# A change to a kernel

A Trainium2 kernel in Tile for eight cores. Each change is traced through the code before it is run; then its result is given, and at the end why.

## The inputs

From the reference program:

~~~python
D_MODEL = 1024
BATCH = 1
SEQ = 512
DEPTH = 1
RET_HEADS = 4
RET_DK = 64
RET_DV = 128
RET_CHUNK = 128
NSA_HEADS = 8
NSA_GROUPS = 2
NSA_HPG = NSA_HEADS // NSA_GROUPS
NSA_DH = 64
CMP_LEN = 32
CMP_STRIDE = 16
CMP_HIDDEN = 128
SLC_LEN = 64
SLC_TOPK = 16
WIN = 512
NSA_QB = 64
D_FF = ((8 * D_MODEL + 3 * 256 - 1) // (3 * 256)) * 256
ROPE_THETA = 10000.0
EPS = 1e-6
NEG = -1e30
FORCE = 1e6
IN_SIZES = (RET_HEADS * RET_DK, RET_HEADS * RET_DK, RET_HEADS * RET_DV, RET_HEADS * RET_DV,
            NSA_HEADS * NSA_DH,
            NSA_GROUPS * NSA_DH, NSA_GROUPS * NSA_DH,
            NSA_GROUPS * NSA_DH, NSA_GROUPS * NSA_DH,
            NSA_GROUPS * NSA_DH, NSA_GROUPS * NSA_DH,
            3 * NSA_HEADS)
IN_COLS = sum(IN_SIZES)
IN_SPLITS = tuple(int(v) for v in np.cumsum(IN_SIZES)[:-1])
MIX_WIDTH = RET_HEADS * RET_DV + NSA_HEADS * NSA_DH
kernel_name = 'hybrid_retention_nsa_block'
_drawn_inputs = setup_float32
def setup_float32(seed: int = 0) -> dict:
    key = jax.random.key(0)
    k = jax.random.split(key, 20)
    def nrm(kk, shape, s):
        return jax.random.normal(kk, shape, jnp.float32) * s
    L, D, DH = DEPTH, D_MODEL, NSA_DH
    return {
        'x': nrm(k[0], (BATCH, SEQ, D), 1.0),
        'c': nrm(k[1], (BATCH, D), 1.0),
        'ln_mix_g': 1.0 + nrm(k[2], (L, D), 0.02),
        'ln_ffn_g': 1.0 + nrm(k[3], (L, D), 0.02),
        'w_ada': nrm(k[4], (L, D, 6 * D), 0.5 * D ** -0.5),
        'b_ada': nrm(k[5], (L, 6 * D), 0.01),
        'w_in': nrm(k[6], (L, D, IN_COLS), D ** -0.5),
        'cmp_pe_k': nrm(k[7], (L, CMP_LEN, DH), 0.02),
        'cmp_w1_k': nrm(k[8], (L, CMP_LEN * DH, CMP_HIDDEN), (CMP_LEN * DH) ** -0.5),
        'cmp_w2_k': nrm(k[9], (L, CMP_HIDDEN, DH), CMP_HIDDEN ** -0.5),
        'cmp_pe_v': nrm(k[10], (L, CMP_LEN, DH), 0.02),
        'cmp_w1_v': nrm(k[11], (L, CMP_LEN * DH, CMP_HIDDEN), (CMP_LEN * DH) ** -0.5),
        'cmp_w2_v': nrm(k[12], (L, CMP_HIDDEN, DH), CMP_HIDDEN ** -0.5),
        'w_out': nrm(k[13], (L, MIX_WIDTH, D), MIX_WIDTH ** -0.5),
        'w_ff_gate': nrm(k[14], (L, D, D_FF), D ** -0.5),
        'w_ff_up': nrm(k[15], (L, D, D_FF), D ** -0.5),
        'w_ff_down': nrm(k[16], (L, D_FF, D), D_FF ** -0.5),
        'ln_final_g': 1.0 + nrm(k[17], (D,), 0.02),
    }
def setup_float32(seed=0):
    import zlib
    import numpy as np
    out = dict(_drawn_inputs(seed))
    spreads = {}
    factors = {'ln_mix_g': 8.0,
     'ln_ffn_g': 8.0,
     'b_ada': 5.059,
     'cmp_pe_k': 8.0,
     'cmp_w1_k': 4.308,
     'cmp_w2_k': 4.128,
     'cmp_pe_v': 51.091,
     'ln_final_g': 8.009}
    for name, (base, spread) in spreads.items():
        noise = np.random.default_rng([zlib.crc32(name.encode()), seed]).standard_normal(out[name].shape)
        drawn = base * np.exp(spread * noise) if base else spread * noise
        out[name] = jnp.asarray(drawn.astype(out[name].dtype))
    for name, factor in factors.items():
        out[name] = (out[name] * factor).astype(out[name].dtype)
    return out
def setup_inputs():
    return {k: jnp.asarray(v).astype(jnp.bfloat16) for k, v in setup_float32(0).items()}
~~~

## The kernel

This version passes the check below.

~~~python
import contextlib
import numpy as np
import ml_dtypes
from concourse import bass, mybir
from concourse.kernels.custom_comms.operand import DstId, remote_transfer
from concourse.libnrt import PhysicalAddress, get_dma_mask_from_physical, logical_to_physical_core_id
F32 = mybir.dt.float32
BF = mybir.dt.bfloat16
F16 = mybir.dt.float16
ACT = mybir.ActivationFunctionType
ALU = mybir.AluOpType
AX = mybir.AxisListType
G = [list(range(8))]
EPS = 1e-6
S, D, NT = 512, 1024, 4
NEG = -1e30
def input_shard_spec():
    allax = ("core_a", "core_b", "hbm")
    return {
        "x": (None, allax, None),
        "c": (None, allax),
        "w_ada": (None, allax, None),
        "w_ff_gate": (None, None, allax),
        "w_ff_up": (None, None, allax),
        "w_ff_down": (None, allax, None),
    }
def _quad_writes(lg, parity):
    first = lg - lg % 4
    src = logical_to_physical_core_id(lg, parity, trn_type="TRN2")
    taken, writes = 0, []
    for member in range(first, first + 4):
        dst = logical_to_physical_core_id(member, parity, trn_type="TRN2")
        free = get_dma_mask_from_physical(src, dst) & ~taken
        mask = sum(1 << e for e in [e for e in range(16) if free >> e & 1][:4])
        taken |= mask
        writes.append((PhysicalAddress.from_phys(dst), mask))
    return writes
def _root_write(lg, parity):
    src, dst = [logical_to_physical_core_id(c, parity, trn_type="TRN2") for c in (lg, lg - lg % 8)]
    return PhysicalAddress.from_phys(dst), get_dma_mask_from_physical(src, dst)
def _tables():
    bf = ml_dtypes.bfloat16
    inv = 10000.0 ** (-np.arange(32) / 32.0)
    d = np.arange(128) % 32
    ang = np.arange(S)[None, :] * inv[d][:, None]
    cang = (np.arange(32) * 16 + 31)[None, :] * inv[d][:, None]
    P = np.zeros((128, 128))
    for o in range(128):
        if o % 64 < 32:
            P[o + 32, o] = -1.0
        else:
            P[o - 32, o] = 1.0
    eye = np.eye(128)
    idup = np.zeros((128, 128))
    pdup = np.zeros((128, 128))
    for hlf in range(2):
        idup[0:64, 64 * hlf:64 * hlf + 64] = eye[0:64, 0:64]
        pdup[0:64, 64 * hlf:64 * hlf + 64] = P[0:64, 0:64]
    f16 = np.concatenate([eye, P, idup, pdup, np.cos(cang), np.sin(cang),
                          np.cos(ang), np.sin(ang)], 1).astype(np.float16)
    i = np.arange(128)
    mqk = np.where(i[None, :] <= i[:, None], 0.0, NEG)
    t = (np.arange(NT)[None, :] * 128 + i[:, None])
    ce = np.arange(32) * 16 + 31
    cm = np.where((ce[None, None, :] <= t[:, :, None]) & (np.arange(32) < 31), 0.0, NEG).reshape(128, 128)
    cmT = np.full((128, S), 0.0)
    cmT[:32] = np.where((ce[:, None] <= np.arange(S)[None, :]) & (np.arange(32) < 31)[:, None], 0.0, NEG)
    valid = (t >= 31).astype(np.float64)
    two = (i[:, None] % 64 == i[None, :] % 64).astype(np.float64)
    b16 = np.concatenate([eye, two, mqk, mqk.T, cm, cmT, valid], 1).astype(bf)
    lg = np.log(1.0 - 2.0 ** (-5.0 - np.arange(4)))
    dec = np.zeros((8, 128, 256), np.float16)
    for r in range(8):
        qt = (np.arange(8)[:, None] * 64 + 32 * (r % 2) + np.arange(32)[None, :]).reshape(-1)
        dd = qt[None, :] - i[:, None]
        dec[r] = np.where(dd >= 0, np.exp(lg[r // 2] * np.maximum(dd, 0)), 0.0)
    return f16, b16, dec
def kernel(tc, ins, outs):
    nc = tc.nc
    f16t, b16t, dect = _tables()
    cf = nc.inline_tensor(f16t, name="cf16")
    cb = nc.inline_tensor(b16t, name="cb16")
    cd = nc.inline_tensor(dect, name="cdec")
    rl = np.zeros((3, 128, 2), np.float32)
    rl[:, :, 1] = 1.0
    rl[1] = (1.0, 0.0)
    crole = nc.inline_tensor(rl, name="crole")
    mm = nc.tensor.matmul
    act, vec, pool, sync = nc.scalar, nc.vector, nc.gpsimd, nc.sync
    ts, tt, stt = vec.tensor_scalar, vec.tensor_tensor, vec.scalar_tensor_tensor
    with tc.tile_pool(name="sb", bufs=1) as sb, tc.tile_pool(name="wk", bufs=2) as wk, \
            tc.psum_pool(name="pso", bufs=1) as pso, tc.psum_pool(name="ps", bufs=7) as psp, contextlib.ExitStack() as stack, tc.manual_schedule():
        def ps(shape, dt=F32):
            return psp.tile(shape, dt, name="b", tag="b")
        def sbt(shape, dt, name):
            return sb.tile(shape, dt, name=name)
        dsts = {}
        for n, shape, dt in (("ev0", [128, 8, 16], F32), ("eHt0", [128, 8, 320], F16), ("eHt1", [128, 8, 192], F16), ("eD", [128, 4, S], F16),
                             ("eC", [128, 8, 64], F32), ("eR", [128, 8, 32], BF), ("eN", [128, 8, 64], BF), ("ev16", [128, 8, 32], F32), ("eS", [128, 8, 64], F32),
                             ("eH0", [128, 8, 128], BF), ("eH1", [128, 8, 384], BF),
                             ("eF0", [128, 8, 192], BF), ("eF1", [128, 8, 192], BF), ("eF2", [128, 8, 128], BF),
                             ("eO00", [64, 8, 256], BF), ("eO01", [64, 8, 256], BF), ("eO10", [64, 8, 256], BF), ("eO11", [64, 8, 256], BF)):
            dsts[n] = sbt(shape, dt, n)
        for n in ("eO00", "eO01", "eO10", "eO11"):
            pool.memset(dsts[n][:], 0.0)
        cc = stack.enter_context(tc.collective(replica_groups=G, shared_outs=[t[:] for t in dsts.values()], sems=len(dsts)))
        sem = dict(zip(dsts, cc.sems))
        def gather(n, src, pat="R p f -> S p R f", kind="repeat"):
            inc = cc.remote_dma_broadcast_einops(dsts[n][:], src, remote_sem=sem[n], **{kind: pat})
            cc.wait_inc(sem[n], inc, acquire=[dsts[n][:]])
        def quad_gather(n, src):
            dst = dsts[n]
            for arm in tc.SwitchCoreId([mybir.EngineType.Pool]):
                lg = arm.logical % 128
                cc.remote_dma_fused([
                    remote_transfer(dst_ids=[DstId(rid=pa.rid, pnc=pa.pnc)], dma_engine_mask=mask,
                                    remote_sem=sem[n].sem, src=src, dst=dst[:, lg % 4])
                    for pa, mask in _quad_writes(lg, arm.node_id_4 & 1)])
            cc.wait_inc(sem[n], 16, acquire=[dst[:]])
        def send_root(pieces):
            total = sum(bin(_root_write(lg, 0)[1]).count("1") for lg in range(8))
            for arm in tc.SwitchCoreId([mybir.EngineType.Pool]):
                lg = arm.logical % 128
                pa, mask = _root_write(lg, arm.node_id_4 & 1)
                for n, src in pieces:
                    cc.remote_dma_fused([remote_transfer(dst_ids=[DstId(rid=pa.rid, pnc=pa.pnc)], dma_engine_mask=mask,
                                                         remote_sem=sem[n].sem, src=src, dst=dsts[n][:, lg % 8])])
                if lg % 8 == 0:
                    for n, _ in pieces:
                        cc.wait_inc(sem[n], total, acquire=[dsts[n][:]])
        def bc(ap, n=64):
            return ap.unsqueeze(2).broadcast_to([128, ap.shape[1], n])
        wada = sbt([128, 6144], BF, "wada")
        cv = sbt([128, 1], BF, "cv")
        xo = sbt([64, D], BF, "xo")
        cfs = sbt([128, 576], F16, "cfs")
        cos = sbt([128, 1024], F16, "cos")
        vr = sbt([64, 128], BF, "vr")
        cbs = sbt([128, 1156], BF, "cbs")
        wadav = ins["w_ada"][0]
        act.dma_start(out=xo[:], in_=ins["x"][0])
        sync.dma_start(out=wada[:, 0:2048], in_=wadav[:, 0:2048])
        pid = sync.partition_id()
        vpid = vec.partition_id()
        act.dma_start(out=cv[:], in_=ins["c"][0].rearrange("(p o) -> p o", o=1))
        act.dma_start(out=cbs[:, 0:256], in_=cb[:, 0:256])
        act.dma_start(out=vr[0:48, :], in_=ins["b_ada"][0].rearrange("(k p) -> k p", p=128))
        act.dma_start(out=cfs[:], in_=cf[:, 0:576])
        act.dma_start(out=vr[48:56, :], in_=ins["ln_mix_g"][0].rearrange("(k p) -> k p", p=128))
        act.dma_start(out=vr[56:64, :], in_=ins["ln_ffn_g"][0].rearrange("(k p) -> k p", p=128))
        act.preload_act_table_set("natural_log_exp_and_others")
        gr, i4, i3, rh = pid // 4, pid % 4, (pid % 4) % 3, pid // 2
        vi4, vg4 = vpid % 4, (vpid // 4) * 4
        win = ins["w_in"][0].rearrange("(k p) c -> p k c", p=128)
        def lw(dst, off, n):
            sync.dma_start(out=dst, in_=win[:, :, bass.ds(off, n)])
        wD = sbt([128, 8, 128], BF, "wD")
        wA = sbt([128, 8, 128], BF, "wA")
        w1 = sbt([128, 8, 128], BF, "w1")
        pe = sbt([8, 128], BF, "pe")
        vf = sbt([8, 128], BF, "vf")
        role = sbt([128, 2], F32, "role")
        lw(wD[:, :, 0:64], gr * 64 + i3 * 128 + ((i3 + 1) // 2) * 128 + 2048, 64)
        lw(wD[:, :, 64:128], gr * 64 + i3 * 128 + ((i3 + 1) // 2) * 256 + 2176, 64)
        sync.dma_start(out=cos[:], in_=cf[:, 576:1600])
        sync.dma_start(out=role[:], in_=crole[bass.ds(i3, 1)].rearrange("o p c -> (o p) c"))
        lw(wA[:, :, 0:64], pid * 64 + 1536, 64)
        lw(wA[:, :, 64:128], rh * 64 + 256, 64)
        al, lo, hi = slice(0, 128), slice(0, 64), slice(64, 128)
        idf, Pf, idd, Pd = cfs[:, 0:128], cfs[:, 128:256], cfs[:, 256:384], cfs[:, 384:512]
        ccos, csin = cfs[:, 512:544], cfs[:, 544:576]
        idb, two, mqk, mkq = cbs[:, 0:128], cbs[:, 128:256], cbs[:, 256:384], cbs[:, 384:512]
        cmq, cmk, valid = cbs[:, 512:640], cbs[0:32, 640:1152], cbs[:, 1152:1156]
        ones = sbt([128, 128], BF, "ones")
        vec.memset(ones[:], 1.0)
        epsc = sbt([128, 1], F32, "epsc")
        vec.memset(epsc[:], EPS)
        vaug = sbt([128, NT, 2, 65], F16, "vaug")
        pool.memset(vaug[:], 1.0)
        kraw = sbt([64, 32], F16, "kraw")
        vc = sbt([32, 65], BF, "vc")
        pool.memset(kraw[:], 0.0)
        pool.memset(vc[:], 0.0)
        pool.memset(vc[:, 64:65], 1.0)
        def rstd(out, ms, n, part=128):
            act.activation(out, ms, ACT.Ln, scale=1.0 / n, bias=epsc[0:part])
            act.activation(out, out, ACT.Exp, scale=-0.5)
        pw = pso.tile([128, 8, 64], F32, name="pw", tag="o")
        wsrc = sbt([128, 512], BF, "wsrc")
        pool.memset(wsrc[:], 0.0)
        def warm(n, dst):
            for _ in range(n):
                mm(dst.rearrange("p k t -> p (k t)") if len(dst.shape) == 3 else dst, lhsT=wsrc[:, 0:128], rhs=wsrc[:], start=True, stop=True)
        cc_ = sbt([128, 1], F32, "cc_")
        ce = sbt([128, 1], F32, "ce")
        csl = sbt([128, 1], F16, "csl")
        ss2 = sbt([64, 2], F32, "ss2")
        rs = sbt([64, 1], F32, "rs")
        junk = sbt([64, D], BF, "junk")
        act.activation(junk[:, 0:512], xo[:, 0:512], ACT.Square, accum_out=ss2[:, 0:1])
        stt(out=junk[:, 512:1024], in0=xo[:, 512:1024], scalar=1.0, in1=xo[:, 512:1024], op0=ALU.mult, op1=ALU.mult, accum_out=ss2[:, 1:2])
        ts(out=cc_[:], in0=cv[:], scalar1=-40.0, scalar2=None, op0=ALU.max)
        tt(out=rs[:], in0=ss2[:, 0:1], in1=ss2[:, 1:2], op=ALU.add)
        act.activation(ce[:], cc_[:], ACT.Exp, scale=-1.0)
        rstd(rs[:], rs[:], D, 64)
        ts(out=ce[:], in0=ce[:], scalar1=1.0, scalar2=None, op0=ALU.add)
        vec.reciprocal(out=ce[:], in_=ce[:])
        tt(out=csl[:], in0=ce[:], in1=cc_[:], op=ALU.mult)
        md = sbt([128, 48], F32, "md")
        vT = sbt([128, 64], F32, "vT")
        bT8 = sbt([128, 48], F32, "bT8")
        def mod_part(lo_, hi_):
            n = hi_ - lo_
            mp = ps([128, n])
            for c in range(lo_, hi_):
                mm(mp[:, c - lo_:c - lo_ + 1], lhsT=wada[:, c * 128:c * 128 + 128], rhs=csl[:], start=True, stop=True)
            return mp
        def mod_send(mp, lo_, hi_):
            mo = sbt([128, hi_ - lo_], F32, f"mo{lo_}")
            tt(out=mo[:], in0=mp[:], in1=bT8[:, lo_:hi_], op=ALU.add)
            gather(f"ev{lo_}", mo[:])
        def mod_done(lo_, hi_):
            vec.tensor_reduce(out=md[:, lo_:hi_], in_=dsts[f"ev{lo_}"][:].rearrange("p r c -> p c r"), axis=AX.X, op=ALU.add)
        pv = ps([128, 64], BF)
        nc.tensor.transpose(pv[:], vr[:], idb[0:64, 0:64])
        act.activation(vT[:], pv[:], ACT.Copy)
        xn = sbt([64, D], F16, "xn")
        ts(out=xn[:], in0=xo[:], scalar1=rs[:], scalar2=None, op0=ALU.mult)
        mp1 = mod_part(0, 16)
        ts(out=bT8[:], in0=vT[:, 0:48], scalar1=0.125, scalar2=None, op0=ALU.mult)
        mod_send(mp1, 0, 16)
        pt = ps([128, 8, 64], F16)
        for k in range(8):
            nc.tensor.transpose(pt[:, k], xn[:, k * 128:k * 128 + 128], idf[0:64, 0:64])
        xnT = sbt([128, 8, 64], F16, "xnT")
        act.copy(xnT[:], pt[:])
        px = ps([128, 8, 64], BF)
        for k in range(8):
            nc.tensor.transpose(px[:, k], xo[:, k * 128:k * 128 + 128], idb[0:64, 0:64])
        xT = sbt([128, 8, 64], F32, "xT")
        act.copy(xT[:], px[:])
        ppid = nc.tensor.partition_id()
        warm(11, pw[:])
        mod_done(0, 16)
        a1 = sbt([128, 8], F32, "a1")
        stt(out=a1[:], in0=md[:, 8:16], scalar=1.0, in1=vT[:, 48:56], op0=ALU.add, op1=ALU.mult)
        hO = [sbt([128, 5, 64], F16, "hO0"), sbt([128, 3, 64], F16, "hO1")]
        for k in range(5):
            ts(out=hO[0][:, k], in0=xnT[:, k], scalar1=a1[:, k:k + 1], scalar2=md[:, k:k + 1], op0=ALU.mult, op1=ALU.add)
        for k in range(5, 8):
            act.activation(hO[1][:, k - 5], xnT[:, k], ACT.Identity, bias=md[:, k:k + 1], scale=a1[:, k:k + 1])
        eHt = [dsts["eHt0"], dsts["eHt1"]]
        for i in range(2):
            gather(f"eHt{i}", hO[i][:].rearrange("p k t -> p (k t)"))
        wB = sbt([128, 8, 64], BF, "wB")
        wV = sbt([128, 8, 152], BF, "wV")
        wR = sbt([128, 8, 128], BF, "wR")
        dec = sbt([128, 256], F16, "dec")
        w2 = sbt([128, 2, 64], BF, "w2")
        wo = sbt([128, 8, D], BF, "wo")
        vec.tensor_copy(out=wB[0:1, 0, 0:1], in_=hO[1][0:1, 2, 0:1])
        lw(wB[:, :, :], rh * 64, 64)
        lw(wV[:, :, 0:128], rh * 128 + 512, 128)
        sync.dma_start(out=wV[:, :, 128:152], in_=win[:, :, 2816:2840])
        lw(wR[:], rh * 128 + 1024, 128)
        sync.dma_start(out=dec[:], in_=cd[bass.ds(pid, 1)].rearrange("o p q -> (o p) q"))
        for i, n in enumerate(("k", "v")):
            sync.dma_start(out=w1[64 * i:64 * i + 64], in_=ins["cmp_w1_" + n][0][bass.ds(i4 * 512, 512)].rearrange("(l d) h -> d l h", d=64))
        for i, n in enumerate(("k", "v")):
            sync.dma_start(out=pe[:, 64 * i:64 * i + 64], in_=ins["cmp_pe_" + n][0][bass.ds(i4 * 8, 8)])
            sync.dma_start(out=w2[:, i], in_=ins["cmp_w2_" + n][0])
        sync.dma_start(out=cbs[:, 256:1156], in_=cb[:, 256:1156])
        sync.dma_start(out=vf[:], in_=ins["ln_final_g"].rearrange("(k p) -> k p", p=128))
        rot = sbt([128, 1024], F16, "rot")
        ts(out=rot[:, 0:512], in0=cos[:, 0:512], scalar1=role[:, 0:1], scalar2=role[:, 1:2], op0=ALU.mult, op1=ALU.add)
        ts(out=rot[:, 512:1024], in0=cos[:, 512:1024], scalar1=role[:, 0:1], scalar2=None, op0=ALU.mult)
        def hk(k):
            return eHt[k // 5][:, :, (k % 5) * 64:(k % 5) * 64 + 64]
        jh = vpid % 2
        pjh = ppid % 2
        def hkh(k):
            return eHt[k // 5][:, :, bass.ds(pjh * 32 + (k % 5) * 64, 32)]
        def proj(w, out, rhs, ks=range(8)):
            for k in ks:
                mm(out, lhsT=w[:, k, :], rhs=rhs(k), start=k == 0, stop=k == 7)
        def muls(p, sl, n, c, s, name):
            raw = sbt([128, n], F16, name + "r")
            t1 = sbt([128, n], F16, name + "1")
            t2 = sbt([128, n], F16, name + "2")
            act.copy(raw[sl], p)
            rv_ = raw[sl]
            t1v, t2v = t1[sl], t2[sl]
            if len(c.shape) == 3:
                rv_, t1v, t2v = [z.rearrange("p (r i) -> p r i", i=32) for z in (rv_, t1v, t2v)]
            tt(out=t1v, in0=rv_, in1=c, op=ALU.mult)
            tt(out=t2v, in0=rv_, in1=s, op=ALU.mult)
            return t1, t2
        vproj_ps = {}
        def vproj(q2):
            p = ps([128, 2, 152])
            vproj_ps[q2] = p
            for qq in range(2):
                q = 2 * q2 + qq
                for k in range(8):
                    for s_ in range(2):
                        mm(p[64 * s_:64 * s_ + 64, qq], lhsT=hk(k)[:, 2 * q + s_], rhs=wV[:, k], start=k == 0, stop=k == 7)
        def vevac(q2):
            p = vproj_ps[q2]
            vec.tensor_copy(out=rv[:, 2 * q2:2 * q2 + 2], in_=p[:, :, 0:128])
            gv = p[:, :, 128:152].rearrange("p q (b h) -> p q b h", b=3)[:, :, :, bass.ds(vpid, 1)].rearrange("p q b o -> p q (b o)")
            ts(out=den[:, 2 * q2:2 * q2 + 2], in0=gv, scalar1=-40.0, scalar2=None, op0=ALU.max)
        rv = sbt([128, NT, 128], BF, "rv")
        den = sbt([128, NT, 3], F32, "den")
        kR = sbt([128, S], F16, "kR")
        qR = sbt([128, 256], F16, "qR")
        qd = sbt([128, S], F16, "qd")
        mD = sbt([128, S], F16, "mD")
        eD = dsts["eD"]
        pD, pA = ps([128, S]), ps([128, S])
        proj(wD, pD[:], hk, range(5))
        proj(wA, pA[:], hk, range(5))
        proj(wD, pD[:], hk, range(5, 8))
        dr = sbt([128, S], F16, "dr")
        d1 = sbt([128, S], F16, "d1")
        d2 = sbt([128, S], F16, "d2")
        act.copy(dr[:], pD[:])
        tt(out=d1[:], in0=pD[:], in1=rot[:, 0:512], op=ALU.mult)
        tt(out=d2[:], in0=dr[:], in1=rot[:, 512:1024], op=ALU.mult)
        proj(wA, pA[:], hk, range(5, 8))
        pDr = ps([128, S])
        mm(pDr[:], lhsT=idf, rhs=d1[:], start=True, stop=False)
        mm(pDr[:], lhsT=Pf, rhs=d2[:], start=False, stop=True)
        pB = ps([128, 256])
        proj(wB, pB[lo].rearrange("p (r i) -> p r i", i=32), hkh)
        act.copy(mD[:], pDr[:])
        quad_gather("eD", mD[:])
        a1_, a2_ = muls(pA[:], al, S, cos[:, 0:512], cos[:, 512:1024], "ar")
        pool.tensor_copy(out=wada[0:1, 2048:2049], in_=mD[0:1, 0:1])
        sync.dma_start(out=wada[:, 2048:4096], in_=wadav[:, 2048:4096])
        w2r = sbt([128, 64], BF, "w2r")
        pool.tensor_scalar(out=w2r[:, 0:32], in0=w2[:, 0, 32:64], scalar1=-1.0, scalar2=None, op0=ALU.mult)
        pool.tensor_copy(out=w2r[:, 32:64], in_=w2[:, 0, 0:32])
        cv4 = cos[:].rearrange("p (c r i) -> p c r i", c=2, i=64)
        b1_, b2_ = muls(pB[lo], lo, 256, cv4[lo, 0, :, bass.ds(jh * 32, 32)], cv4[lo, 1, :, bass.ds(jh * 32, 32)], "br")
        vproj(0)
        vevac(0)
        pQ, pK, pq = ps([128, S]), ps([128, S]), ps([128, 256])
        mm(pQ[:], lhsT=idd[lo], rhs=a1_[lo], start=True, stop=False)
        mm(pK[:], lhsT=idf[hi], rhs=a1_[hi], start=True, stop=False)
        mm(pQ[:], lhsT=Pd[lo], rhs=a2_[lo], start=False, stop=True)
        mm(pK[:], lhsT=Pf[hi], rhs=a2_[hi], start=False, stop=True)
        mm(pq[:], lhsT=idd[lo], rhs=b1_[lo], start=True, stop=False)
        mm(pq[:], lhsT=Pd[lo], rhs=b2_[lo], start=False, stop=True)
        act.copy(kR[hi], pK[hi])
        act.activation(qR[hi], pq[hi], ACT.Copy, scale=0.125)
        act.activation(qd[:], pQ[:], ACT.Copy, scale=0.125)
        aT = sbt([128, 640], BF, "aT")
        off = [0, 256, 448, 576]
        rgc = sbt([128, 256], F32, "rgc")
        sgl = sbt([128, 256], F32, "sgl")
        ysq = sbt([128, 256], BF, "ysq")
        yg = sbt([128, 256], F32, "yg")
        yl = sbt([128, 256], F32, "yl")
        mR = sbt([128, 8, 32], BF, "mR")
        eR = dsts["eR"]
        cS = sbt([128, 32, 8], F16, "cS")
        pp = ps([128, 8], BF)
        nc.tensor.transpose(pp[:, 0:8], pe[:], idb[0:8, 0:8])
        vec.tensor_copy(out=cS[:, 31], in_=pp[:, 0:8])
        vproj(1)
        vevac(1)
        rs0, rs1 = ps([128, 448]), ps([128, 192])
        def rdst(kt):
            n = 256 - 64 * kt
            return rs0[:, off[kt]:off[kt] + n] if kt < 2 else rs1[:, off[kt] - 448:off[kt] - 448 + n]
        def decay(kt):
            n = 256 - 64 * kt
            tt(out=aT[:, off[kt]:off[kt] + n], in0=rdst(kt), in1=dec[:, 0:n], op=ALU.mult)
        for kt in range(NT):
            mm(rdst(kt), lhsT=kR[hi, kt * 128:kt * 128 + 128], rhs=qR[hi, kt * 64:256], start=True, stop=True)
        pR = pw[:, 0:4].rearrange("p k t -> p (k t)")
        prv = pR.rearrange("p (r i) -> p r i", i=32)
        proj(wR, prv, hkh, range(4))
        act.activation(den[:], den[:], ACT.Exp, scale=-1.0)
        CC = eD[:, 0].rearrange("p (m h l) -> p m h l", h=2, l=8)
        VV = eD[:, 2]
        KK = eD[:, 1]
        vec.tensor_copy(out=cS[:, 0:31], in_=CC[:, bass.ds(vi4 // 2, 31), bass.ds(vi4 % 2, 1)].rearrange("p m o l -> p m (o l)"))
        pc_ = [ps([128, 32]), ps([128, 32])]
        for l in range(8):
            for i in range(2):
                sl = slice(64 * i, 64 * i + 64)
                mm(pc_[i][:], lhsT=w1[sl, l], rhs=cS[sl, :, l], start=l == 0, stop=l == 7)
        hp = sbt([128, 2, 32], F32, "hp")
        for i in range(2):
            act.copy(hp[:, i], pc_[i][:])
        gather("eC", hp[:].rearrange("p i n -> p (i n)"))
        pool.tensor_copy(out=wada[0:1, 4096:4097], in_=hp[0:1, 0, 0:1])
        sync.dma_start(out=wada[:, 4096:6144], in_=wadav[:, 4096:6144])
        sync.dma_start(out=wo[:, 0:4], in_=ins["w_out"][0][0:512].rearrange("(h p) c -> p h c", p=128))
        sync.dma_start(out=wo[:, 4:8], in_=ins["w_out"][0][512:1024].rearrange("(h p) c -> p h c", p=128))
        wg = sbt([128, 8, 352], BF, "wg")
        wu = sbt([128, 8, 352], BF, "wu")
        wd = sbt([128, 3, D], BF, "wd")
        sync.dma_start(out=wg[:], in_=ins["w_ff_gate"][0].rearrange("(k p) c -> p k c", p=128))
        for kt in range(NT):
            decay(kt)
        nm = sbt([128, 3, NT], F32, "nm")
        dg = sbt([128, 3, S], BF, "dg")
        rows = {1: lo, 2: hi}
        qs_ = lambda q: slice(q * 128, q * 128 + 128)
        def diag(b, q, eng=None):
            if eng is vec:
                ts(out=dg[:, b, qs_(q)], in0=idb, scalar1=nm[:, b, q:q + 1], scalar2=None, op0=ALU.mult)
            else:
                act.activation(dg[:, b, qs_(q)], idb, ACT.Copy, scale=nm[:, b, q:q + 1])
        sc = {}
        def scores(qs):
            for b in (1, 2):
                sc[b, qs] = ps([128, 128 * sum(q + 1 for q in qs)])
            o = 0
            for q in qs:
                for b in (1, 2):
                    mm(sc[b, qs][:, o:o + 128 * q + 128], lhsT=qd[rows[b], qs_(q)], rhs=KK[rows[b], 0:128 * q + 128], start=o == 0, stop=False)
                o += 128 * q + 128
            for b in (1, 2):
                o = 0
                for q in qs:
                    o += 128 * q + 128
                    mm(sc[b, qs][:, o - 128:o], lhsT=idb, rhs=mqk, start=False, stop=q == qs[-1])
        def maxima(qs, bs=(1, 2), key=None, o=0):
            for q in qs:
                for b in bs:
                    vec.tensor_reduce(out=nm[:, b, q:q + 1], in_=sc[b, key or qs][:, o:o + 128 * q + 128], axis=AX.X, op=ALU.max, negate=True)
                o += 128 * q + 128
        def diags(qs, engs=(None, None)):
            for q in qs:
                for b in (1, 2):
                    diag(b, q, engs[b - 1])
        st, PT, pO = {}, {}, {}
        def scoresT(qs):
            for b in (1, 2):
                st[b, qs] = ps([128, 128 * sum(q + 1 for q in qs)])
            o = 0
            for q in qs:
                for kt in range(q + 1):
                    for b in (1, 2):
                        mm(st[b, qs][:, o:o + 128], lhsT=KK[rows[b], qs_(kt)], rhs=qd[rows[b], qs_(q)], start=o == 0, stop=False)
                    o += 128
            for b in (1, 2):
                o = 0
                for q in qs:
                    o += 128 * q + 128
                    mm(st[b, qs][:, o - 128:o], lhsT=idb, rhs=mkq, start=False, stop=False)
        def exps(b, qs):
            e = sbt([128, 128 * sum(q + 1 for q in qs)], BF, f"PT{b}{qs[0]}")
            act.activation(e[:], st[b, qs][:], ACT.Exp)
            PT[b, qs] = e
        def probs(qs, evac=True):
            for b in (1, 2):
                o = 0
                for q in qs:
                    n = q + 1
                    mm(st[b, qs][:, o:o + 128 * n].rearrange("p (k q) -> p k q", q=128), lhsT=ones[:],
                       rhs=dg[:, b, qs_(q)].unsqueeze(1).broadcast_to([128, n, 128]), start=False, stop=q == qs[-1])
                    o += 128 * n
                if evac:
                    exps(b, qs)
        def values(qs):
            o = 0
            for q in qs:
                for b in (1, 2):
                    for kt in range(q + 1):
                        mm(pO[q // 2][:, b, q % 2], lhsT=PT[b, qs][:, o + 128 * kt:o + 128 * kt + 128], rhs=vaug[:, kt, b - 1], start=kt == 0, stop=kt == q)
                o += 128 * q + 128
        Q3, Q2, Q1 = (3,), (2,), (0, 1)
        hs = sbt([128, 2, 32], F32, "hs")
        hx = sbt([128, 2, 31], F32, "hx")
        hl = sbt([128, 2, 31], F32, "hl")
        hid = sbt([128, 2, 31], F16, "hid")
        kc1 = sbt([64, 2, 32], F32, "kc1")
        kcT = sbt([64, 32], F16, "kcT")
        pool.memset(kcT[:], 0.0)
        scores(Q3)
        maxima(Q3)
        diags(Q3)
        scores(Q2)
        pvt = ps([128, NT, 128], F16)
        for q in range(NT):
            nc.tensor.transpose(pvt[:, q], VV[:, qs_(q)], idf)
        act.copy(vaug[:, :, :, 0:64], pvt[:].rearrange("p q (b d) -> p q b d", b=2))
        maxima(Q2, (1,))
        vec.tensor_reduce(out=hs[:].rearrange("p i n -> p (i n)"), in_=dsts["eC"][:, bass.ds(vg4, 4)].rearrange("p r c -> p c r"), axis=AX.X, op=ALU.add)
        for i in range(2):
            ts(out=hx[:, i], in0=hs[:, i, 0:31], scalar1=hs[:, i, 31:32], scalar2=-40.0, op0=ALU.add, op1=ALU.max)
        maxima(Q2, (2,))
        act.activation(hl[:], hx[:], ACT.Exp, scale=-1.0)
        act.activation(hl[:], hl[:], ACT.Ln, bias=1.0)
        act.activation(hl[:], hl[:], ACT.Exp, scale=-1.0)
        scoresT(Q3)
        proj(wR, prv, hkh, range(4, 8))
        ts(out=rgc[:], in0=pR, scalar1=-40.0, scalar2=None, op0=ALU.max)
        tt(out=hid[:], in0=hl[:], in1=hx[:], op=ALU.mult)
        diags(Q2, (vec, vec))
        probs(Q3)
        scores(Q1)
        pY = ps([128, 256])
        for kt in range(NT):
            n = 256 - 64 * kt
            mm(pY[:, kt * 64:256], lhsT=rv[:, kt], rhs=aT[:, off[kt]:off[kt] + n], start=kt == 0, stop=kt == NT - 1)
        act.activation(ysq[:], pY[:], ACT.Square)
        pk = ps([128, 3, 64])
        scoresT(Q2)
        mm(pk[0:64, 0, 0:31], lhsT=w2[:, 0], rhs=hid[:, 0], start=True, stop=True)
        mm(pk[0:64, 1, 0:31], lhsT=w2r[:], rhs=hid[:, 0], start=True, stop=True)
        mm(pk[0:31, 2], lhsT=hid[:, 1], rhs=w2[:, 1], start=True, stop=True)
        probs(Q2)
        maxima((0,), key=Q1)
        tt(out=kc1[:, :, 0:31], in0=pk[0:64, 0:2, 0:31], in1=cfs[lo, 512:576].rearrange("p (c n) -> p c n", c=2)[:, :, 0:31], op=ALU.mult)
        tt(out=kcT[:, 0:31], in0=kc1[:, 0, 0:31], in1=kc1[:, 1, 0:31], op=ALU.add)
        maxima((1,), key=Q1, o=128)
        diags(Q1, (None, vec))
        act.copy(vc[0:31, 0:64], pk[0:31, 2])
        pc = ps([128, NT, 32])
        pct = ps([32, S])
        scoresT(Q1)
        for q in range(NT):
            mm(pc[:, q], lhsT=qd[lo, qs_(q)], rhs=kcT[:], start=q == 0, stop=False)
        for q in range(NT):
            mm(pc[:, q], lhsT=idb, rhs=cmq[:, q * 32:q * 32 + 32], start=False, stop=q == 3)
        vec.tensor_reduce(out=nm[:, 0], in_=pc[:], axis=AX.X, op=ALU.max, negate=True)
        for q in range(4):
            diag(0, q, vec)
        mm(pct[:], lhsT=kcT[:], rhs=qd[lo, :], start=True, stop=False)
        mm(pct[:], lhsT=idb[0:32, 0:32], rhs=cmk, start=False, stop=False)
        act.activation(sgl[:], rgc[:], ACT.Exp, scale=-1.0)
        act.activation(sgl[:], sgl[:], ACT.Ln, bias=1.0)
        pool.tensor_scalar(out=sgl[:], in0=sgl[:], scalar1=2.0, scalar2=None, op0=ALU.mult)
        probs(Q1, evac=False)
        mm(pct[:], lhsT=ones[:, 0:32], rhs=dg[:, 0], start=False, stop=True)
        exps(1, Q1)
        pcx = sbt([32, S], BF, "pcx")
        act.activation(pcx[:], pct[:], ACT.Exp)
        exps(2, Q1)
        tt(out=yg[:], in0=rgc[:], in1=pY[:], op=ALU.mult)
        ts(out=den[:], in0=den[:], scalar1=1.0, scalar2=None, op0=ALU.add)
        vec.reciprocal(out=den[:], in_=den[:])
        tt(out=den[:, :, 0], in0=den[:, :, 0], in1=valid, op=ALU.mult)
        pN = ps([128, 256])
        mm(pN[:], lhsT=ones[:], rhs=ysq[:], start=True, stop=True)
        act.activation(yl[:], pN[:], ACT.Ln, scale=1.0 / 128, bias=epsc[:])
        pool.tensor_tensor(out=yl[:], in0=yl[:], in1=sgl[:], op=ALU.add)
        for h in (1, 0):
            pO[h] = ps([128, 3, 2, 65])
        values(Q3)
        values(Q2)
        values(Q1)
        lr = sbt([128, 3, NT], F32, "lr")
        yt = sbt([128, 3, NT, 64], BF, "yt")
        ynb = sbt([128, NT, 64], BF, "ynb")
        mN = sbt([128, 8, 64], BF, "mN")
        eN = dsts["eN"]
        dn = den[:].rearrange("p q b -> p b q")
        qq = {h: slice(2 * h, 2 * h + 2) for h in (0, 1)}
        for h in (1, 0):
            for q in (2 * h, 2 * h + 1):
                mm(pO[h][:, 0, q % 2], lhsT=pcx[:, qs_(q)], rhs=vc[:], start=True, stop=True)
        for h in (1, 0):
            vec.reciprocal(out=lr[:, :, qq[h]], in_=pO[h][:, :, :, 64])
        for h in (1, 0):
            tt(out=lr[:, :, qq[h]], in0=dn[:, :, qq[h]], in1=lr[:, :, qq[h]], op=ALU.mult)
        for h in (1, 0):
            tt(out=yt[:, :, qq[h]], in0=pO[h][:, :, :, 0:64], in1=lr[:, :, qq[h]].unsqueeze(3).broadcast_to([128, 3, 2, 64]), op=ALU.mult)
        for h in (1, 0):
            tt(out=yt[:, 0, qq[h]], in0=yt[:, 0, qq[h]], in1=yt[:, 1, qq[h]], op=ALU.add)
        for h in (1, 0):
            tt(out=ynb[:, qq[h]], in0=yt[:, 0, qq[h]], in1=yt[:, 2, qq[h]], op=ALU.add)
        act.activation(yl[:], yl[:], ACT.Exp, scale=-0.5)
        pool.tensor_tensor(out=mR[:].rearrange("p s i -> p (s i)"), in0=yg[:], in1=yl[:], op=ALU.mult)
        gather("eR", mR[:], "R p S f -> S p R f", "rearrange")
        mp2 = mod_part(16, 48)
        mo2 = sbt([128, 32], F32, "mo2")
        act.copy(mo2[:], mp2[:])
        pool.tensor_tensor(out=mo2[:], in0=mo2[:], in1=bT8[:, 16:48], op=ALU.add)
        gather("ev16", mo2[:])
        wbank = ps([128, 512])
        warm(4, wbank[:])
        for h in (1, 0):
            pynh = ps([128, 256], BF)
            for q in (0, 1):
                for s_ in range(2):
                    nc.tensor.transpose(pynh[64 * s_:64 * s_ + 64, qs_(q)], ynb[:, 2 * h + q], idb)
            if h:
                act.copy(mN[:, 4:8].rearrange("p s t -> p (s t)"), pynh[:])
            else:
                vec.tensor_copy(out=mN[:, 0:4].rearrange("p s t -> p (s t)"), in_=pynh[:])
        gather("eN", mN[:], "R p S f -> S p R f", "rearrange")
        for k in range(8):
            for h in range(4):
                mm(pw[:, k], lhsT=wo[:, h, k * 128:k * 128 + 128], rhs=eR[:, 2 * h:2 * h + 2], start=k == 0 and h == 0, stop=False)
        vec.tensor_copy(out=wu[0:1, 0, 0:1], in_=mN[0:1, 0, 0:1])
        sync.dma_start(out=wu[:], in_=ins["w_ff_up"][0].rearrange("(k p) c -> p k c", p=128))
        eNp = sbt([128, 4, 64], BF, "eNp")
        vec.tensor_copy(out=eNp[lo], in_=eN[lo, 0::2])
        vec.tensor_copy(out=eNp[hi], in_=eN[hi, 1::2])
        for k in range(8):
            ks = slice(k * 128, k * 128 + 128)
            for h in range(4):
                mm(pw[:, k], lhsT=wo[:, 4 + h, ks], rhs=eNp[:, h], start=False, stop=k == 7 and h == 3)
        mod_done(16, 48)
        ga1, sh2, sc2, ga2 = [md[:, 16 + 8 * i:24 + 8 * i] for i in range(4)]
        a2 = sbt([128, 8], F32, "a2")
        stt(out=a2[:], in0=sc2, scalar=1.0, in1=vT[:, 56:64], op0=ALU.add, op1=ALU.mult)
        sh2h = sbt([128, 8], F16, "sh2h")
        vec.tensor_copy(out=sh2h[:], in_=sh2)
        gaa = sbt([128, 8], F32, "gaa")
        tt(out=gaa[:], in0=ga1, in1=a2[:], op=ALU.mult)
        xa = sbt([128, 8, 64], F32, "xa")
        tt(out=xa[:], in0=xT[:], in1=bc(a2[:]), op=ALU.mult)
        u = sbt([128, 8, 64], F32, "u")
        h2 = sbt([128, 8, 64], BF, "h2")
        eH = [dsts["eH0"], dsts["eH1"]]
        for i, hh in enumerate((slice(0, 2), slice(2, 8))):
            tt(out=u[:, hh], in0=pw[:, hh], in1=bc(gaa[:, hh]), op=ALU.mult)
            tt(out=h2[:, hh], in0=u[:, hh], in1=xa[:, hh], op=ALU.add)
            gather(f"eH{i}", h2[:, hh].rearrange("p k t -> p (k t)"))
        x1 = sbt([128, 8, 64], F32, "x1")
        sqx = sbt([128, 8, 64], BF, "sqx")
        h0, h1 = slice(0, 4), slice(4, 8)
        for hh in (h0, h1):
            tt(out=x1[:, hh], in0=pw[:, hh], in1=bc(ga1[:, hh]), op=ALU.mult)
        for hh in (h0, h1):
            tt(out=x1[:, hh], in0=x1[:, hh], in1=xT[:, hh], op=ALU.add)
            act.activation(sqx[:, hh], x1[:, hh], ACT.Square)
        r1 = sbt([128, 64], F32, "r1")
        wbank = ps([128, 512])
        warm(6, wbank[:])
        pb = ps([128, 6])
        for f in range(3):
            m = 128 if f < 2 else 96
            for w_, j in ((wg, 0), (wu, 1)):
                for k in range(8):
                    mm(pb[0:m, 2 * f + j:2 * f + j + 1], lhsT=w_[:, k, f * 128:f * 128 + m], rhs=sh2h[:, k:k + 1], start=k == 0, stop=k == 7)
        fb = sbt([128, 6], F32, "fb")
        vec.tensor_copy(out=fb[:, 0:4], in_=pb[:, 0:4])
        vec.tensor_copy(out=fb[0:96, 4:6], in_=pb[0:96, 4:6])
        def h2k(k):
            e, k = (eH[0], k) if k < 2 else (eH[1], k - 2)
            return e[:, :, k * 64:k * 64 + 64]
        acts, pgu = [], []
        def fmm(f, ks):
            m = 128 if f < 2 else 96
            for w_, p in zip((wg, wu), pgu[f]):
                for k in ks:
                    mm(p[0:m], lhsT=w_[:, k, f * 128:f * 128 + m], rhs=h2k(k), start=k == 0, stop=k == 7)
        for f in range(3):
            pgu.append((ps([128, S]), ps([128, S])))
            fmm(f, range(0, 2))
        pss = ps([128, 64])
        for k in range(8):
            mm(pss[:], lhsT=ones[:], rhs=sqx[:, k], start=k == 0, stop=k == 7)
        rstd(r1[:], pss[:], D)
        gather("eS", r1[:])
        act.preload_act_table_set("silu_and_others")
        rall = dsts["eS"][:].rearrange("p r t -> p (r t)")
        pool.tensor_copy(out=wd[0:1, 0, 0:1], in_=r1[0:1, 0:1])
        sync.dma_start(out=wd[:, 0:2], in_=ins["w_ff_down"][0][0:256].rearrange("(k p) c -> p k c", p=128))
        sync.dma_start(out=wd[0:96, 2], in_=ins["w_ff_down"][0][256:352])
        gf = sbt([128, 8], F32, "gf")
        pg8 = ps([128, 8], BF)
        nc.tensor.transpose(pg8[:], vf[:], idb[0:8, 0:8])
        vec.tensor_copy(out=gf[:], in_=pg8[:])
        for f in range(3):
            m = 128 if f < 2 else 96
            pg, pu = pgu[f]
            fmm(f, range(2, 8))
            gs = wk.tile([128, S], F32, name="fgs")
            us = wk.tile([128, S], F32, name="fus")
            sl = wk.tile([128, S], F32, name="fsl")
            tt(out=gs[0:m], in0=pg[0:m], in1=rall[0:m], op=ALU.mult)
            act.activation(sl[0:m], gs[0:m], ACT.Silu, bias=fb[0:m, 2 * f:2 * f + 1])
            tt(out=us[0:m], in0=pu[0:m], in1=rall[0:m], op=ALU.mult)
            a = sbt([128, S], BF, f"act{f}")
            stt(out=a[0:m], in0=us[0:m], scalar=fb[0:m, 2 * f + 1:2 * f + 2], in1=sl[0:m], op0=ALU.add, op1=ALU.mult)
            acts.append(a)
        act.preload_act_table_set("natural_log_exp_and_others")
        x2 = sbt([128, 8, 64], F32, "x2")
        x2g = sbt([128, 8, 64], BF, "x2g")
        sq2 = sbt([128, 8, 64], BF, "sq2")
        pieces = ((0, 1, 2), (3, 4, 5), (6, 7))
        mF = [sbt([128, 8, len(ks), 64], BF, f"mF{i}") for i, ks in enumerate(pieces)]
        eF = [dsts[f"eF{i}"] for i in range(3)]
        pd = {}
        def down(k, fs):
            if k == 7:
                pd[k] = [ps([128, 256]), ps([128, 256])]
            elif k not in pd:
                pd[k] = ps([128, S])
            for f in fs:
                m = 128 if f < 2 else 96
                if k == 7:
                    for z in range(2):
                        mm(pd[k][z][:], lhsT=wd[0:m, f, k * 128:k * 128 + 128], rhs=acts[f][0:m, 256 * z:256 * z + 256], start=f == 0, stop=f == 2)
                    continue
                mm(pd[k][:], lhsT=wd[0:m, f, k * 128:k * 128 + 128], rhs=acts[f][0:m, :], start=f == 0, stop=f == 2)
        def scaled(i, j, k, eng, s0=0, s1=8):
            o, p = mF[i][:, s0:s1, j], (pd[k][s0 // 4] if k == 7 else pd[k])[:].rearrange("p (s t) -> p s t", t=64)
            if eng is act:
                act.activation(o, p, ACT.Copy, scale=ga2[:, k:k + 1])
            else:
                ts(out=o, in0=p, scalar1=ga2[:, k:k + 1], scalar2=None, op0=ALU.mult)
        for k in range(3):
            down(k, (0, 1))
        for i, ks in enumerate(pieces):
            for j, k in enumerate(ks):
                down(k, (2,) if i == 0 else range(3))
                if k == 7:
                    scaled(i, j, k, act, 0, 4)
                    scaled(i, j, k, vec, 4, 8)
                else:
                    scaled(i, j, k, (act, vec)[k % 2])
            gather(f"eF{i}", mF[i][:].rearrange("p s k t -> p s (k t)"), "R p S f -> S p R f", "rearrange")
        pt2 = [ps([128, 256], BF), ps([128, 256], BF)]
        p3 = ps([128, 1])
        for i, ks in enumerate(pieces):
            kk = slice(ks[0], ks[-1] + 1)
            pf = ps([128, len(ks), 64])
            for r in range(8):
                mm(pf[:].rearrange("p k t -> p (k t)"), lhsT=idb, rhs=eF[i][:, r], start=r == 0, stop=r == 7)
            tt(out=x2[:, kk], in0=pf[:], in1=x1[:, kk], op=ALU.add)
            act.activation(sq2[:, kk], x2[:, kk], ACT.Square)
            tt(out=x2g[:, kk], in0=x2[:, kk], in1=bc(gf[:, kk]), op=ALU.mult)
        def turned(ks):
            for k in ks:
                d0 = 64 * (k // 4)
                nc.tensor.transpose(pt2[(k % 4) // 2][d0:d0 + 64, (k % 2) * 128:(k % 2) * 128 + 128], x2g[:, k], idb)
        def sums(ks):
            for k in ks:
                for dh in range(2):
                    mm(p3[64 * dh:64 * dh + 64], lhsT=sq2[:, k], rhs=ones[:, 0:1], start=k == 0, stop=k == 7)
        turned(pieces[0])
        sums(range(6))
        turned(pieces[1])
        sums(pieces[2])
        turned(pieces[2])
        r2 = sbt([128, 1], F32, "r2")
        rstd(r2[:], p3[:], D)
        mO = sbt([128, 2, 256], BF, "mO")
        ts(out=mO[:, 0], in0=pt2[0][:], scalar1=r2[:], scalar2=None, op0=ALU.mult)
        act.activation(mO[:, 1], pt2[1][:], ACT.Copy, scale=r2[:])
        order = [(i, dh) for i in range(2) for dh in range(2)]
        send_root([(f"eO{i}{dh}", mO[64 * dh:64 * dh + 64, i]) for i, dh in order])
        ov = outs[0][0].rearrange("(r t) d -> t r d", t=64)
        for i, dh in order:
            (sync, act)[dh].dma_start(out=ov[:, :, dh * 512 + i * 256:dh * 512 + i * 256 + 256], in_=dsts[f"eO{i}{dh}"][:])
~~~

## The check

Each version is built for the chip and then run in the instruction-level simulator with its race detector on. The run must end, and the outputs must be finite and agree with the reference within bounds. A version can fail by a data race, a semaphore race, a deadlock, NaN or inf, wrong values, a read of memory that it has not written, or a refusal by the build. The simulator fills memory that was never written with NaN and refuses most reads of bytes that still belong to an earlier tile. Tile gives a tile its slot at its first write; tiles of one tag take their slots in the order in which the code first writes them, while other ready work may be reordered; a deadlock over slots is found when the kernel is built. The race detector takes semaphore waits and drains, with what follows from them, as order. Queue order serves between TensorE's matmuls and transposes, except in the row-tile case below; on another engine it does not order a compute instruction's write after an earlier compute instruction's read, whatever the distance. It also counts as data races, when nothing orders them, two engines on one PSUM bank and 32-partition quadrant, reads included; two matmuls from different row tiles of one tiling mode into one bank and quadrant; and two Pool instructions in which different Q7 cores both read or both write the same 16 partitions, the cores being counted from each operand's start partition. A wait on an engine's compute instruction covers its earlier compute instructions. Most reads of SBUF or PSUM bytes last written under another tensor's name are refused, padding included.

## Change 1, to the kernel above

~~~diff
--- before.py
+++ after.py
@@ -101,8 +101,6 @@
                              ("eF0", [128, 8, 192], BF), ("eF1", [128, 8, 192], BF), ("eF2", [128, 8, 128], BF),
                              ("eO00", [64, 8, 256], BF), ("eO01", [64, 8, 256], BF), ("eO10", [64, 8, 256], BF), ("eO11", [64, 8, 256], BF)):
             dsts[n] = sbt(shape, dt, n)
-        for n in ("eO00", "eO01", "eO10", "eO11"):
-            pool.memset(dsts[n][:], 0.0)
         cc = stack.enter_context(tc.collective(replica_groups=G, shared_outs=[t[:] for t in dsts.values()], sems=len(dsts)))
         sem = dict(zip(dsts, cc.sems))
         def gather(n, src, pat="R p f -> S p R f", kind="repeat"):
~~~

### Trace

1. The diff has one hunk. It removes `for n in ("eO00", "eO01", "eO10", "eO11"):` with `pool.memset(dsts[n][:], 0.0)`. The tiles touched are the four `[64, 8, 256]` BF receive tiles in `sb` (bufs=1, one name each). No shape, semaphore, PSUM tag or index changes.

2. Which writes to the eO tiles remain? Every core's only other writer is `send_root`: `remote_transfer(... src=src, dst=dsts[n][:, lg % 8])`. The destination comes from `_root_write`, whose target is `lg - lg % 8`, logical core 0 of the group. Core 0 sends to core 0, slot 0; core 3 sends to core 0, slot 3; core 7 sends to core 0, slot 7. On core 0 all slots 0..7 are covered. Each piece `mO[64 * dh:64 * dh + 64, i]` is [64, 256], the shape of one slot, so the 64 x 8 x 256 elements are complete there.

3. Does the root read only after that data? Core 0 runs `cc.wait_inc(sem[n], total, acquire=[dsts[n][:]])` for each n, with `total` the sum of the mask bit counts over eight senders. The output DMA on `sync` or `act` reads the acquired tile. On core 0 the removed zeros were fully overwritten, so nothing is lost there.

4. What do cores 1..7 do? `if lg % 8 == 0:` keeps the wait to the root arm. The output loop sits outside the switch: `for i, dh in order: (sync, act)[dh].dma_start(out=ov[:, :, ...], in_=dsts[f"eO{i}{dh}"][:])`. Every core therefore issues four DMAs, each reading all 64 x 8 x 256 elements of its own eO tile. On core 3, say, no peer's `dst` names core 3, because all eight writes go to core 0. With the memset the bytes were 0.0. Without it, no instruction on core 3 and no remote write puts anything in those bytes. The suspicion stands: seven cores read SBUF that was never written.

5. Could another tile's data be there, or another write be hidden? `sb` has bufs=1 and each eO tile has its own name, so its slot is not shared with an earlier tile. The printed lines give the `shared_outs` entry in `tc.collective` no data. The other receive tiles (`ev0`, `eD`, `eF0` and the rest) had no memset, but each is filled on every core by `gather` or `quad_gather` before its reader, with the wait outside any root test. The eO tiles are the only ones filled on one core alone, and that is what the memset covered.

6. Does removing the writer upset the build? A tile's slot is given at first write. The other receive tiles in the same list also have no local compute write and are handed to `shared_outs`, then touched through `acquire`; the eO tiles keep the same `acquire`, inside the arm for `lg % 8 == 0`. Whether that conditional acquire is enough for the builder is not decided by a printed line. Space is unchanged, since the same tiles are still declared.

7. Ordering and semaphores: the memsets were Pool writes with no explicit semaphore in the code. `sem[n]` is still raised only by remote writes and waited for only on the root. Losing the memset also removes a write that the remote writes had to follow, so no race is added. The neighbouring Pool instructions, `pool.memset(vaug[:], 1.0)` and later ones, name other tiles. No deadlock follows: no wait written in the code counted the memset.

8. Does the unwritten read matter, given that cores 1..7 hold no useful result? Those DMAs still execute and copy the bytes into `outs[0]` on their cores. Unwritten SBUF holds NaN in this simulator, and the run is checked both for reads of memory not written and for finite outputs. The previous zeros were finite and initialised. A plain copy does not mask NaN, so both conditions are violated by the same DMA; the read comes before the NaN reaches an output.

9. Weighing: the root's path is sound, and space, semaphores and order are unaffected. The certain fault, on every schedule, is the output DMA on the seven non-root cores reading eO tiles that nobody has written there. It is forecast to be met first as a read of never-written memory; the same bytes showing up as NaN in an output is the next form it could take. A pass would need those cores' reads and outputs to be ignored altogether, which is less likely.

Verdict before the run: it reads memory that it has not written, or goes out of bounds (chance of passing: 7 in 100).

### Result

The version read memory that it had not written, or went out of bounds.

~~~text
concourse.bass_interp.WorkerFailure: Worker process crashed during simulation: 2 (exit code 1), 3 (exit code 1), 4 (exit code 1), 5 (exit code 1), 6 (exit code 1), 7 (exit code 1), 8 (exit code 1)
Worker 2 raised RuntimeError: Attempt to read data for sbuf tensor eO00_122 (id: 20) accessed memory that's uninitialized
(The other workers' errors are in this exception's `raised`, and on stderr.)
~~~

## Trying a fix

Step 4 found this fault: the message's `eO00_122`, refused in worker 2 and likely also in workers 3 to 8, is the first of four tiles that `send_root` fills on core 0 only. Every core reads them, so every core must receive them; `gather` supplies that without the memsets.

~~~diff
--- before.py
+++ after.py
@@ -748,5 +748,6 @@
         act.activation(mO[:, 1], pt2[1][:], ACT.Copy, scale=r2[:])
         order = [(i, dh) for i in range(2) for dh in range(2)]
-        send_root([(f"eO{i}{dh}", mO[64 * dh:64 * dh + 64, i]) for i, dh in order])
+        for i, dh in order:
+            gather(f"eO{i}{dh}", mO[64 * dh:64 * dh + 64, i])
         ov = outs[0][0].rearrange("(r t) d -> t r d", t=64)
         for i, dh in order:
~~~

Each sender writes its [64, 256] piece into its slot on all eight cores, so all 8 slots are filled and every output DMA follows the acquire. Space and semaphore number stay the same; each tile keeps its own semaphore, with the count returned by the send. The new risk is the broadcast's handling of 64 partitions starting at partition 64, which no other `gather` uses. Pushing everywhere also leaves no core's output unwritten. Chance of passing: 80 in 100.

The patched version passed the check.

The run confirms that the eO tiles are readable once each core receives all eight pieces; the patched version was not run on a chip. The patch cures the fault and gives up the send to one root: each sender now reaches eight cores, and `send_root` and `_root_write` stay unused. "every core must receive them" is too strong: issuing the output DMAs on the root alone would also remove the unwritten reads, though no run tested that.

## Why change 1 failed

The rule that decides the case, that a read of unwritten memory is refused, comes from the check and the message. Before the change the `pool.memset` loop protected the non-roots' reads. An announced count orders such a read but writes no bytes.

On a chip the non-roots would copy leftover SBUF bytes to their outputs; whether anyone uses those outputs is not printed, so harm is unclear (not run).

The trace in hindsight. Steps 4 and 5 decided it, and both hold. Step 7 is false where it says that `sem[n]` is waited for only on the root. `cc.wait_inc` only announces a count; the join after the switch pads the other arms up to the root's total, and the output DMAs that follow wait for that total on every core. The fault does not turn on this. Step 6 left open whether the conditional acquire suits the builder; the result settles that the build went through and the simulation began. Step 8's ordering, the refused read ahead of NaN in an output, is borne out by the message. The non-root outputs' use was left out of the printed code, and step 9 marked that doubt. The patched version does not settle it, since there all cores receive the full result.

To carry over. When a memset of a receive tile is removed, list which cores the remote writes reach and which cores read the tile; a send to one root leaves the other cores' unconditional reads without a writer.
